# A change to a kernel

A Trainium2 kernel in Tile for eight cores. Each change is traced through the code before it is run; then its result is given, and at the end why.

## The inputs

From the reference program:

~~~python
D_MODEL = 1024
BATCH = 1
SEQ = 256
DEPTH = 4
N_MIXERS = 3
N_A_LAYERS = (DEPTH + 2) // 3
N_B_LAYERS = (DEPTH + 1) // 3
N_C_LAYERS = DEPTH // 3
N_MOD = 9
D_FF = 2816
HEAD_DIM = 64
BLOCK = 128
NORM_EPS = 1e-6
DA_HEADS = D_MODEL // (2 * HEAD_DIM)
DA_V_DIM = 2 * HEAD_DIM
SUBLN_EPS = 1e-5
RW_HEADS = D_MODEL // HEAD_DIM
RW_DECAY_LORA = 64
RW_ICLR_LORA = 64
RW_GATE_LORA = 160
RW_LNX_EPS = 64e-5
SW_Q_HEADS = D_MODEL // HEAD_DIM
SW_KV_HEADS = 2
SW_GROUP = SW_Q_HEADS // SW_KV_HEADS
SW_WINDOW = 128
SW_Q_DIM = SW_Q_HEADS * HEAD_DIM
SW_KV_DIM = SW_KV_HEADS * HEAD_DIM
kernel_name = "hybrid_diffattn_rwkv7_swasink_macaron"
_first_inputs = setup_float32
~~~

The reference program's inputs, by name, type and shape, before any split over the cores:

~~~text
x: bfloat16 [1, 256, 1024]
c: bfloat16 [1, 1024]
norm_g: bfloat16 [4, 3, 1024]
ada_w: bfloat16 [4, 1024, 9216]
ada_b: bfloat16 [4, 9216]
ffn_w_in: bfloat16 [4, 2, 1024, 5632]
ffn_w_out: bfloat16 [4, 2, 2816, 1024]
da_w_qkv: bfloat16 [2, 1024, 3072]
da_w_o: bfloat16 [2, 1024, 1024]
da_q_norm_g: bfloat16 [2, 64]
da_k_norm_g: bfloat16 [2, 64]
da_lambda: bfloat16 [2, 4, 64]
da_subln_g: bfloat16 [2, 128]
rw_mu: bfloat16 [1, 6, 1024]
rw_w_rkv: bfloat16 [1, 3, 1024, 1024]
rw_w_o: bfloat16 [1, 1024, 1024]
rw_decay_w0: bfloat16 [1, 1024]
rw_decay_w1: bfloat16 [1, 1024, 64]
rw_decay_w2: bfloat16 [1, 64, 1024]
rw_iclr_a0: bfloat16 [1, 1024]
rw_iclr_a1: bfloat16 [1, 1024, 64]
rw_iclr_a2: bfloat16 [1, 64, 1024]
rw_gate_g1: bfloat16 [1, 1024, 160]
rw_gate_g2: bfloat16 [1, 160, 1024]
rw_k_k: bfloat16 [1, 1024]
rw_k_a: bfloat16 [1, 1024]
rw_r_k: bfloat16 [1, 16, 64]
rw_lnx_g: bfloat16 [1, 1024]
rw_lnx_b: bfloat16 [1, 1024]
sw_w_qkv: bfloat16 [1, 1024, 1280]
sw_w_o: bfloat16 [1, 1024, 1024]
sw_q_norm_g: bfloat16 [1, 64]
sw_k_norm_g: bfloat16 [1, 64]
sw_sinks: bfloat16 [1, 16]
~~~

## The kernel

This version passes the check below. Parts that the changes do not touch are left out, as marked.

~~~python
import math
import numpy as np
import concourse.bass as bass
import concourse.tile as tile
from concourse import mybir
F32 = mybir.dt.float32
BF = mybir.dt.bfloat16
FH = mybir.dt.float16
AF = mybir.ActivationFunctionType
OP = mybir.AluOpType
AX = mybir.AxisListType
GROUPS = [list(range(8))]
T = 128
ALL = ("core_a", "core_b", "hbm")
KSC = float(2.0 ** 16)
def input_shard_spec():
    return {
        "x": (None, None, ALL),
        "norm_g": (None, None, ALL),
        "ada_w": (None, None, ALL),
        "ada_b": (None, ALL),
        "ffn_w_out": (None, None, ALL, None),
# ... lines 23 to 38 left out
def _const_table():
# ... lines 40 to 42 left out
    def add(name, a):
        nonlocal off
        full = np.zeros((128, a.shape[1]), np.float32)
        full[: a.shape[0]] = a
        cols[name] = (off, a.shape[1])
        parts.append(full)
        off += a.shape[1]
# ... lines 50 to 59 left out
    incl = (j[:, None] <= j[None, :]).astype(np.float32)
    add("amask", np.block([[strict, incl], [strict, incl]]))
    t, s = j[:, None], j[None, :]
    lv = []
# ... lines 64 to 67 left out
    add("lvT", np.concatenate([m.T for m in lv], axis=1))
    return np.concatenate(parts, axis=1).astype(np.float32), cols
def kernel(tc: tile.TileContext, ins: dict, outs: list) -> None:
    nc = tc.nc
    from contextlib import ExitStack
    es = ExitStack()
    V, S, P, PE = nc.vector, nc.scalar, nc.gpsimd, nc.tensor
    cp = es.enter_context(tc.sbuf_pool(name="cp", bufs=1))
    wp = es.enter_context(tc.sbuf_pool(name="wp", bufs=3))
    sb = es.enter_context(tc.sbuf_pool(name="sb", bufs=1))
    pp = es.enter_context(tc.psum_pool(name="pp", bufs=3))
    cnt = [0]
    COMMON = {f"{n}{h}" for n in ("tg", "tu", "fb", "hl", "x2", "ssm", "ssr", "rs", "hn", "msg", "rec", "x", "fe", "hm", "pm", "pr", "y", "xb", "outm") for h in range(2)} | {"modm", "modr"}
    def psum(h=2):
        cnt[0] += 1
        return pp.tile([128, 512], F32, name=f"ps{cnt[0]}", tag=f"ps{h}", bufs=2 if h == 2 else 3)
    cur_pool = [sb]
    def st(shape, dt, tag, bufs=None):
        cnt[0] += 1
        kw = {} if bufs is None else {"bufs": bufs}
        return (sb if tag in COMMON else cur_pool[0]).tile(shape, dt, name=f"{tag}_{cnt[0]}", tag=tag, **kw)
    pid = nc.sync.partition_id()
    vpid = nc.vector.partition_id()
    S.preload_act_table_set("natural_log_exp_and_others")
    hist = []
    SYNC = mybir.DependencyInfo(mybir.DependencyClass.Sync, mybir.DependencyReason.DATA)
    def wload(out, in_, depth=2):
        d = nc.sync.dma_start(out=out, in_=in_)
        if len(hist) >= depth:
            tc.add_manual_dep(d.ins, hist[-depth].ins.name, SYNC, reason="bounded prefetch")
        hist.append(d)
    table, cols = _const_table()
    ctab = nc.inline_tensor(table, name="ctab")
    ct = cp.tile([128, table.shape[1]], F32, name="ct")
    def C(name):
        o, n = cols[name]
        return ct[:, o : o + n]
    R = {}
    tiles = {}
    class Rows:
        def __init__(self, nm, n):
            self.t = cp.tile([n, 128], BF, name=f"rows{nm}")
            self.p = cp.tile([128, n], F32, name=f"prm{nm}")
            self.n, self.nm, self.used = n, nm, 0
        def add(self, eng, name, src, n, dup=False):
            R[name] = (self, self.used)
            for hh in range(2) if dup else (0,):
                dst = self.t[self.used : self.used + n, hh * 64 : hh * 64 + 64] if dup else self.t[self.used : self.used + n, :]
                eng.dma_start(out=dst, in_=src)
            self.used += n
        def finish(self):
            assert self.used == self.n
            ps = pp.tile([128, 128], BF, name=f"pst_{self.nm}", tag="ps2", bufs=2)
            PE.transpose(ps[:, 0 : self.n], self.t[:], identb[0 : self.n, 0 : self.n])
            V.tensor_copy(self.p[:], ps[:, 0 : self.n])
    def PR(name, k=0, n=1):
        r, o = R[name]
        return r.p[:, o + k : o + k + n]
    ra = Rows("a", 56)
    ra.add(nc.sync, "c", ins["c"][0].rearrange("(k p) -> k p", p=128), 8)
    nc.scalar.dma_start(out=ct[:, 0:256], in_=ctab[:, 0:256])
    adaw = {}
    def load_ada(i, depth=2):
        adaw[i] = wp.tile([128, 8, 1152], BF, name=f"adaw{i}", tag="ada", bufs=1)
        src = ins["ada_w"][i].rearrange("(k p) f -> p k f", p=128)
        for k in range(8):
            wload(adaw[i][:, k, :], src[:, k, :], depth)
# ... lines 135 to 137 left out
    xrow = cp.tile([128, 2, 128], BF, name="xrow")
# ... lines 139 to 150 left out
    lamt = cp.tile([128, 2, 4, 64], BF, name="lamt")
# ... lines 152 to 155 left out
    sinkb = cp.tile([128, 2], BF, name="sinkb")
    nc.gpsimd.dma_start(out=sinkb[:], in_=ins["sw_sinks"][0].partition_broadcast(128))
    identb = cp.tile([128, 128], BF, name="identb")
    V.tensor_copy(identb[:], C("ident"))
    kc = cp.tile([128, 8], F32, name="kc")
# ... lines 161 to 163 left out
    def sigmoid(out, in_, bias=None):
        r = slice(0, in_.shape[0])
        S.activation(out, in_, AF.Relu, bias=C40[r] if bias is None else bias)
        S.activation(out, out, AF.Exp, scale=-1.0, bias=C40[r])
        S.activation(out, out, AF.Ln, bias=ONE[r])
        S.activation(out, out, AF.Exp, scale=-1.0)
    ra.finish()
    ce = cp.tile([128, 8], F32, name="ce")
    sigmoid(ce[:], PR("c", 0, 8))
    V.tensor_mul(ce[:], ce[:], PR("c", 0, 8))
    cond = cp.tile([128, 8, 2], BF, name="cond")
    V.tensor_copy(cond[:, :, 0], ce[:])
    V.tensor_sub(cond[:, :, 1], ce[:], cond[:, :, 0])
    coming = {}
    def exchange(out_ap, in_ap, stream, **pat):
        with tc.collective(replica_groups=GROUPS, shared_outs=[out_ap], sems=1, stream=stream) as cc:
            (r,) = cc.sems
            inc = cc.remote_dma_broadcast_einops(out_ap, in_ap, remote_sem=r, **pat)
        assert stream not in coming
        coming[stream] = lambda: cc.wait_inc(r, inc, acquire=[out_ap])
    def arrive(stream):
        coming.pop(stream)()
    def allgather(out_ap, in_ap, pat, stream):
        exchange(out_ap, in_ap, stream, repeat=pat)
    def alltoall(out_ap, in_ap, stream):
        exchange(out_ap, in_ap, stream, rearrange="R p S f -> S p R f")
    MOD = {}
    def do_mod(i):
        ps = psum()
        for b in range(9):
            yield "p", 0.45
            for k in range(8):
                PE.matmul(ps[:, 2 * b : 2 * b + 2], adaw[i][:, k, b * 128 : (b + 1) * 128], cond[:, k, :], start=k == 0, stop=k == 7)
        yield "w", 2.6
        msg = st([128, 9], F32, "modm")
        V.tensor_reduce(msg[:], ps[:, 0:18].rearrange("p (b s) -> p b s", s=2), AX.X, OP.add)
        V.tensor_add(msg[:], msg[:], PR("ada_b", 9 * i, 9))
        rec = st([128, 8, 9], F32, "modr")
        allgather(rec[:], msg[:], "R p b -> S p R b", "C")
        yield "w", 0.6
        arrive("C")
        own = cp.tile([128, 9, 1], F32, name=f"mod{i}")
        view = rec[:].rearrange("p r b -> p (r b)").rearrange("p (j c) -> p j c", c=8)
        V.tensor_copy(own[:], view[:, :, bass.ds(vpid, 1)])
        m = {}
        gsx = cp.tile([128, 6], F32, name=f"gs{i}")
        shb = cp.tile([128, 3, 2, 1], BF, name=f"shb{i}")
        for n in range(3):
            V.tensor_scalar(gsx[:, n : n + 1], own[:, 3 * n + 1, :], 1.0, PR("norm_g", 3 * i + n), OP.add, OP.mult)
            V.tensor_copy(shb[:, n, 0, :], own[:, 3 * n, :])
            V.tensor_tensor(shb[:, n, 1, :], own[:, 3 * n, :], shb[:, n, 0, :], OP.subtract)
            m[n] = (gsx[:, n : n + 1], own[:, 3 * n, :], shb[:, n])
            V.tensor_scalar(gsx[:, 3 + n : 4 + n], own[:, 3 * n + 2, :], 1.0 if n == 1 else 0.5, None, OP.mult)
        m["g"] = [gsx[:, 3 + n : 4 + n] for n in range(3)]
        MOD[i] = m
    W = {}
    ffnbuf = []
    for n in range(2):
        ffnbuf.append((wp.tile([128, 8, 704], BF, name=f"win{n}", bufs=1), wp.tile([128, 3, 1024], BF, name=f"wout{n}", bufs=1)))
        P.memset(ffnbuf[n][1][0:32, 2, :], 0.0)
    def load_ffn(i, j, depth=2):
        win, wo = ffnbuf[(2 * i + j) % 2]
        src = ins["ffn_w_in"][i, j].rearrange("(k p) f -> p k f", p=128)
        for g in range(2):
            for k in range(0, 8, 2):
                wload(win[:, k : k + 2, g * 352 : (g + 1) * 352], src[:, k : k + 2, bass.ds(pid * 352 + g * 2816, 352)], depth)
        for kb in range(2):
            wload(wo[:, kb, :], ins["ffn_w_out"][i, j][kb * 128 : (kb + 1) * 128, :], depth)
        wload(wo[32:128, 2, :], ins["ffn_w_out"][i, j][256:352, :], depth)
        W["ffn", i, j] = (win, wo)
    def kp(ap):
        return ap.rearrange("(k p) f -> p k f", p=128)
    def load_da(j):
        wq = wp.tile([128, 8, 3, 128], BF, name=f"wqkv{j}", tag="wqkv", bufs=1)
        src = kp(ins["da_w_qkv"][j])
        for g in range(3):
            wload(wq[:, :, g, :], src[:, :, bass.ds(pid * 128 + g * 1024, 128)])
        wo = wp.tile([128, 8, 128], BF, name=f"dawo{j}", tag="mixwo", bufs=2)
        wload(wo[:], kp(ins["da_w_o"][j]))
        W["da", j] = (wq, wo)
    def load_rw(w1, wt):
        wr = wt.tile([128, 3, 8, 128], BF, name="wrkv")
        for n in range(3):
            wload(wr[:, n], kp(ins["rw_w_rkv"][0, n]))
        wl = wt.tile([128, 8, 288], BF, name="wlora")
# ... lines 249 to 251 left out
        w2 = w1.tile([128, 4, 128], BF, name="wl2")
# ... lines 253 to 256 left out
        wo = wp.tile([128, 8, 128], BF, name="rwwo", tag="mixwo", bufs=2)
        wload(wo[:], kp(ins["rw_w_o"][0]))
        W['rwprep'] = lambda: rw_prep(w1, wt, wr, wl, w2, wo)
    def rw_prep(w1, wt, wr, wl, w2, wo):
        cur = w1.tile([128, 3, 8, 128], FH, name="wcur")
        prv = w1.tile([128, 3, 8, 128], FH, name="wprv")
        mu = PR("mu", 0, 48).rearrange("p (n k) -> p n k", k=8)
        def mub(n, w):
            return mu[:, n, :].unsqueeze(2).broadcast_to([128, 8, w])
        tmp = wt.tile([128, 8, 160], F32, name="wtmp")
        tmp2 = wt.tile([128, 8, 160], F32, name="wtmp2")
# ... lines 268 to 272 left out
        lcur = w1.tile([128, 8, 288], FH, name="lcur")
        lprv = w1.tile([128, 8, 288], FH, name="lprv")
        lol = w1.tile([128, 2, 8, 64], FH, name="lol")
# ... lines 276 to 285 left out
    def load_sw():
        wq = wp.tile([128, 8, 3, 128], BF, name="wqkvs", tag="wqkv", bufs=1)
        src = kp(ins["sw_w_qkv"][0])
        wload(wq[:, :, 0, :], src[:, :, bass.ds(pid * 128, 128)])
        kv = nc.sync.snap(pid // 4)
        for g in range(2):
            for d in range(2):
                wload(wq[:, :, 1 + g, d * 64 : d * 64 + 64], src[:, :, bass.ds(kv * 64 + (1024 + 128 * g), 64)])
        wo = wp.tile([128, 8, 128], BF, name="swwo", tag="mixwo", bufs=2)
        wload(wo[:], kp(ins["sw_w_o"][0]))
        W["sw"] = (wq, wo)
    def rsqrt(out, in_, scale, eps):
        S.activation(out, in_, AF.Ln, scale=scale, bias=eps)
        S.activation(out, out, AF.Exp, scale=-0.5)
    def split2(dst_hi, dst_lo, src):
        S.copy(dst_hi, src)
        V.tensor_tensor(dst_lo, src, dst_hi, OP.subtract)
    HN = ["A", "B"]
    mixpool = lambda nm: tc.sbuf_pool(name=nm, bufs=1, reuse_waits="tile")
    def ss_exchange(h, x2):
        yield "p", 0.3
        ps = psum(h)
        PE.matmul(ps[0:1, 0:T], C("ones")[:, 0:1], x2[:], start=True, stop=True)
        yield "w", 2.4
        sm = st([1, T], F32, f"ssm{h}")
        V.tensor_copy(sm[:], ps[0:1, 0:T])
        sr = st([8, T], F32, f"ssr{h}")
        allgather(sr[:], sm[:], "R p f -> S (R p) f", "s" + HN[h])
        yield "p", 0.3
        arrive("s" + HN[h])
        ps2 = psum(h)
        PE.matmul(ps2[:, 0:T], C("ones")[0:8, :], sr[:], start=True, stop=True)
        rs = st([128, T], F32, f"rs{h}")
        rsqrt(rs[:], ps2[:, 0:T], 1.0 / 1024, EPS6)
        return rs
    def post_norm_exchange(h, x, mod, dt, split):
        gs, sh, shb = mod
        ns = 2 if split else 1
        msg = st([128, ns, T + 1], dt, f"msg{h}")
        V.tensor_scalar(msg[:, 0, 0:T], x, gs, None, OP.mult)
        x2 = st([128, T], F32, f"x2{h}")
        S.activation(x2[:], x, AF.Square)
        if split:
            V.scalar_tensor_tensor(msg[:, 1, 0:T], x, gs, msg[:, 0, 0:T], OP.mult, OP.subtract)
            V.tensor_copy(msg[:, :, T : T + 1], shb)
        else:
            V.tensor_copy(msg[:, 0, T : T + 1], sh)
        rec = st([128, 8, ns, T + 1], dt, f"rec{h}")
        allgather(rec[:].rearrange("p r s f -> p r (s f)"), msg[:].rearrange("p s f -> p (s f)"), "R p f -> S p R f", HN[h])
        yield "w", 0.4
        rs = yield from ss_exchange(h, x2)
        arrive(HN[h])
        return rec, rs
    def norm_exchange(h, x, mod, dt, prevcol):
        gs, sh, _ = mod
        x2 = st([128, T], F32, f"x2{h}")
        S.activation(x2[:], x, AF.Square)
        yield "w", 0.4
        rs = yield from ss_exchange(h, x2)
        yield "w", 4.0
        hn = st([128, T], F32, f"hn{h}")
        V.tensor_tensor(hn[:], x, rs[:], OP.mult)
        msg = st([128, 2, T + 1], dt, f"msg{h}")
        V.tensor_scalar(hn[:], hn[:], gs, sh, OP.mult, OP.add)
        split2(msg[:, 0, 1:], msg[:, 1, 1:], hn[:])
        if prevcol is None:
            V.memset(msg[:, :, 0:1], 0.0)
        else:
            V.tensor_copy(msg[:, :, 0:1], prevcol)
        rec = st([128, 8, 2, T + 1], dt, f"rec{h}")
        allgather(rec[:].rearrange("p r s f -> p r (s f)"), msg[:].rearrange("p s f -> p (s f)"), "R p f -> S p R f", HN[h])
        return msg, rec
    def out_proj(h, o_f32, wo, x, g):
        msg = st([128, 2, T], BF, f"msg{h}")
        split2(msg[:, 0, :], msg[:, 1, :], o_f32)
        rec = st([128, 8, 2, T], BF, f"rec{h}")
        allgather(rec[:].rearrange("p r s f -> p r (s f)"), msg[:].rearrange("p s f -> p (s f)"), "R p f -> S p R f", HN[h])
        yield "w", 2.6
        yield "p", 1.1
        arrive(HN[h])
        ps = psum(h)
        for k in range(8):
            for s in range(2):
                PE.matmul(ps[:, 0:T], wo[:, k, :], rec[:, k, s, :], start=k == 0 and s == 0, stop=k == 7 and s == 1)
        xn = st([128, T], F32, f"x{h}", bufs=3)
        V.scalar_tensor_tensor(xn[:], ps[:, 0:T], g, x, OP.mult, OP.add)
        yield "w", 0.3
        return xn[:]
    def scaled(h, ps, rs, n, dst):
        V.tensor_tensor(dst, ps[:, 0 : n * (T + 1)].rearrange("p (n f) -> p n f", n=n)[:, :, 0:T], rs[:].unsqueeze(1).broadcast_to([128, n, T]), OP.mult)
    def shcol(ps, n):
        return ps[:, 0 : n * (T + 1)].rearrange("p (n f) -> p n f", n=n)[:, :, T]
    def ffn(h, i, j, x, split):
        mod = MOD[i][2 * j]
        g = MOD[i]["g"][2 * j]
        win, wo = W["ffn", i, j]
        ns = 2 if split else 1
        rec, rs = yield from post_norm_exchange(h, x, mod, BF, split)
        pg, pu = psum(h), psum(h)
        T1 = T + 1
        fb = st([128, 9], F32, f"fb{h}")
        e = st([128, 3, T], F32, f"fe{h}")
        for (pt, base) in ((pg, 0), (pu, 352)):
            for m, c0 in enumerate((0, 128, 224)):
                yield "p", 0.6 * ns
                for k in range(8):
                    for s in range(ns):
                        PE.matmul(pt[:, m * T1 : (m + 1) * T1], win[:, k, base + c0 : base + c0 + 128], rec[:, k, s, :], start=k == 0 and s == 0, stop=k == 7 and s == ns - 1)
            if base == 0:
                tg = st([128, 3, T], F32, f"tg{h}")
                scaled(h, pg, rs, 3, tg[:])
                V.tensor_copy(fb[:, 0:3], shcol(pg, 3))
                V.tensor_scalar(fb[:, 3:6], shcol(pg, 3), 40.0, None, OP.add)
                for m in range(3):
                    sigmoid(e[:, m], tg[:, m], fb[:, 3 + m : 4 + m])
        tu = st([128, 3, T], F32, f"tu{h}")
        scaled(h, pu, rs, 3, tu[:])
        V.tensor_copy(fb[:, 6:9], shcol(pu, 3))
        hm = st([128, ns, 384], BF, f"hm{h}")
        for m in range(3):
            V.scalar_tensor_tensor(e[:, m], tg[:, m], fb[:, m : m + 1], e[:, m], OP.add, OP.mult)
            if split:
                V.scalar_tensor_tensor(e[:, m], tu[:, m], fb[:, 6 + m : 7 + m], e[:, m], OP.add, OP.mult)
                split2(hm[:, 0, m * T : (m + 1) * T], hm[:, 1, m * T : (m + 1) * T], e[:, m])
            else:
                V.scalar_tensor_tensor(hm[:, 0, m * T : (m + 1) * T], tu[:, m], fb[:, 6 + m : 7 + m], e[:, m], OP.add, OP.mult)
        yield "w", 1.4 if split else 1.0
        dt = F32 if split else BF
        msg = st([128, 8, T], dt, f"pm{h}", bufs=1)
        for q in range(2):
            py = psum(h)
            for m in range(4):
                yield "p", 0.25 * ns
                for kb in range(3):
                    for s in range(ns):
                        PE.matmul(py[:, m * T : (m + 1) * T], wo[:, kb, (4 * q + m) * 128 : (4 * q + m + 1) * 128], hm[:, s, kb * T : (kb + 1) * T], start=kb == 0 and s == 0, stop=kb == 2 and s == ns - 1)
            dst = msg[:, 4 * q : 4 * q + 4, :].rearrange("p a f -> p (a f)")
            (S.copy if q == 0 else V.tensor_copy)(dst, py[:, :])
        done("ffn", i, j)
        rc = st([128, 8, T], dt, f"pr{h}", bufs=1)
        alltoall(rc[:], msg[:], HN[h])
        yield "w", 3.4 if split else 2.4
        xn = st([128, T], F32, f"x{h}", bufs=3)
        if split:
            arrive(HN[h])
            y = st([128, T], F32, f"y{h}")
            V.tensor_reduce(y[:], rc[:].rearrange("p r f -> p f r"), AX.X, OP.add)
            V.scalar_tensor_tensor(xn[:], y[:], g, x, OP.mult, OP.add)
            yield "w", 1.5
        else:
            yield "p", 0.6
            arrive(HN[h])
            ps = psum(h)
            for r in range(8):
                PE.matmul(ps[:, 0:T], identb[:], rc[:, r, :], start=r == 0, stop=r == 7)
            V.scalar_tensor_tensor(xn[:], ps[:, 0:T], g, x, OP.mult, OP.add)
            yield "w", 0.3
        return xn[:]
    def qknorm(h, t3, gq, gk):
        qk = t3[:, 0:2, :].rearrange("p n f -> p (n f)")
        sq = st([128, 2 * T], F32, f"sq{h}")
        S.activation(sq[:], qk, AF.Square)
        yield "w", 0.5
        yield "p", 0.5
        pm = psum(h)
        PE.matmul(pm[:, 0 : 2 * T], C("bones"), sq[:], start=True, stop=True)
        rs = st([128, 2 * T], F32, f"qrs{h}")
        rsqrt(rs[:], pm[:, 0 : 2 * T], 1.0, EPS6)
        yield "w", 1.2
        qz = st([128, 2, T], F32, f"qz{h}")
        V.memset(qz[64:128, 0, :], 0.0)
        V.memset(qz[0:64, 1, :], 0.0)
        for c in range(2):
            a = slice(64 * c, 64 * c + 64)
            V.scalar_tensor_tensor(qz[a, c, :], t3[a, 0, :], gq[a], rs[a, 0:T], OP.mult, OP.mult)
        kn = st([128, T], F32, f"kn{h}")
        V.scalar_tensor_tensor(kn[:], t3[:, 1, :], gk, rs[:, T : 2 * T], OP.mult, OP.mult)
        yield "w", 0.5
        return qz, kn
    def pe_t(h, dst, src, eng):
        ps = psum(h)
        PE.transpose(ps[:, 0:128], src, C("ident"))
        if eng is S:
            S.copy(dst, ps[:, 0:128])
        else:
            eng.tensor_copy(dst, ps[:, 0:128])
    LAM = {}
    def do_lam(j, li):
        pr = cp.tile([128, 2, 64], F32, name=f"lp{j}")
        for a in range(2):
            V.tensor_tensor(pr[:, a, :], lamt[:, j, 2 * a, :], lamt[:, j, 2 * a + 1, :], OP.mult)
        s2 = cp.tile([128, 2], F32, name=f"ls{j}")
        V.tensor_reduce(s2[:], pr[:], AX.X, OP.add)
        S.activation(s2[:], s2[:], AF.Exp)
        nl = cp.tile([128, 2], F32, name=f"nl{j}")
        V.tensor_tensor(nl[:, 0:1], s2[:, 1:2], s2[:, 0:1], OP.subtract)
        V.tensor_scalar(nl[:, 0:1], nl[:, 0:1], -li, None, OP.add)
        V.tensor_scalar(nl[:, 1:2], PR("subln", j), 1.0 - li, None, OP.mult)
        LAM[j] = nl
    KV = {}
    def qkv(h, i, x, wq, dt, split):
        ns = 2 if split else 1
        rec, rs = yield from post_norm_exchange(h, x, MOD[i][1], dt, split)
        pq = psum(h)
        T1 = T + 1
        for g in range(3):
            yield "p", 0.6 * ns
            for k in range(8):
                for s in range(ns):
                    PE.matmul(pq[:, g * T1 : (g + 1) * T1], wq[:, k, g, :], rec[:, k, s, :], start=k == 0 and s == 0, stop=k == 7 and s == ns - 1)
        t3 = st([128, 3, T], F32, f"t3{h}")
        scaled(h, pq, rs, 3, t3[:])
        tb = st([128, 3], F32, f"tb{h}")
        V.tensor_copy(tb[:], shcol(pq, 3))
        V.tensor_tensor(t3[:], t3[:], tb[:].unsqueeze(2).broadcast_to([128, 3, T]), OP.add)
        yield "w", 1.2
        return t3
    def da(h, i, x, split):
        j = i // 3
        wq, wo = W["da", j]
        t3 = yield from qkv(h, i, x, wq, BF, split)
        qz, kn = yield from qknorm(h, t3, PR("daq", j), PR("dak", j))
        yield "p", 0.3
        vt = st([128, 128], F32, f"vt{h}")
        pe_t(h, vt[:], t3[:, 2, :], S)
        KV["da", j, h] = (kn, vt)
        yield "g", lambda: ("da", j, 0) in KV
        blocks = [KV["da", j, hh] for hh in range(h + 1)]
        nk = 128 * len(blocks)
# ... lines 515 to 525 left out
        sm = st([128, 8], F32, f"smx{h}")
# ... lines 527 to 544 left out
        po = psum(h)
# ... lines 546 to 551 left out
        pm = psum(h)
        PE.matmul(pm[:, 0:T], C("ones"), sq[:], start=True, stop=True)
        rs = st([128, T], F32, f"ors{h}")
        rsqrt(rs[:], pm[:, 0:T], 1.0 / 128, EPS5)
        yield "w", 0.8
        o = st([128, T], F32, f"of{h}")
        V.scalar_tensor_tensor(o[:], po[:, 0:T], LAM[j][:, 1:2], rs[:], OP.mult, OP.mult)
        xn = yield from out_proj(h, o[:], wo, x, MOD[i]["g"][1])
        return xn
    def swa(h, i, x):
        wq, wo = W["sw"]
# ... lines 563 to 565 left out
        ps = psum(h)
# ... lines 567 to 571 left out
        KV["sw", h] = (kn, vz)
        yield "g", lambda: ("sw", 0) in KV
        blocks = [KV["sw", hh] for hh in range(h + 1)]
        nk = 128 * len(blocks)
# ... lines 576 to 582 left out
        for c in range(2):
            if h:
                V.tensor_tensor(sc[:, c, 0:128], pv[:, c, 0:128], C("pmask"), OP.add)
            V.tensor_tensor(sc[:, c, nk - 128 : nk], pv[:, c, nk - 128 : nk], C("cmask"), OP.add)
        sm = st([128, 12], F32, f"swm{h}")
        V.tensor_reduce(sm[:, 0:2], sc[:], AX.X, OP.max)
        V.scalar_tensor_tensor(sm[:, 0:2], sm[:, 0:2], 0.125, sinkb[:], OP.mult, OP.max)
        V.tensor_scalar(sm[:, 2:4], sm[:, 0:2], -1.0, None, OP.mult)
        yield "w", 1.8
        for c in range(2):
            S.activation(sc[:, c, :], sc[:, c, :], AF.Exp, scale=0.125, bias=sm[:, 2 + c : 3 + c], accum_out=sm[:, 4 + c : 5 + c])
        V.tensor_tensor(sm[:, 6:8], sinkb[:], sm[:, 0:2], OP.subtract)
        S.activation(sm[:, 6:8], sm[:, 6:8], AF.Exp)
        yield "w", 1.0
        V.tensor_tensor(sm[:, 6:8], sm[:, 6:8], sm[:, 4:6], OP.add)
        V.reciprocal(sm[:, 8:10], sm[:, 6:8])
        aT = st([128, 2, len(blocks), 128], F32, f"saT{h}")
        for c in range(2):
            V.tensor_scalar(sc[:, c, :], sc[:, c, :], sm[:, 8 + c : 9 + c], None, OP.mult)
        yield "w", 0.8
        for c in range(2):
            yield "p", 0.3 * len(blocks)
            for b in range(len(blocks)):
                pe_t(h, aT[:, c, b, :], sc[:, c, b * 128 : (b + 1) * 128], S if b else V)
        yield "w", 0.4
        yield "p", 0.6 * len(blocks)
        po = psum(h)
# ... lines 610 to 616 left out
        xn = yield from out_proj(h, o[:], wo, x, MOD[i]["g"][1])
        return xn
    RW = {}
    def rwkv(h, i, x):
        cur, prv, lcur, lprv, lol, w2, wo = W["rw"]
        yield "g", lambda: h == 0 or "prev" in RW
        msg, rec = yield from norm_exchange(h, x, MOD[i][1], FH, RW.get("prev"))
        if h == 0:
            pcol = cp.tile([128, 2, 1], FH, name="rwprev")
            V.tensor_copy(pcol[:], msg[:, :, T : T + 1])
            RW["prev"] = pcol[:]
            ng = cp.tile([128, 3], F32, name="rwneg")
            V.tensor_scalar(ng[:, 0:1], PR("rw_decay_w0"), 40.0, None, OP.add)
            V.tensor_scalar(ng[:, 1:2], PR("rw_iclr_a0"), 40.0, None, OP.add)
            V.tensor_scalar(ng[:, 2:3], PR("rw_k_a"), -1.0, 1.0, OP.mult, OP.add)
            s0 = cp.tile([128, 128], F32, name="rws0")
            V.memset(s0[:], 0.0)
            RW["neg"] = ng
            RW["S"] = {0: s0[:]}
        ng = RW["neg"]
        cu = slice(1, T + 1)
        pv = slice(0, T)
        yield "w", 2.4
        arrive(HN[h])
        pl2 = psum(h)
        pl = pl2[:, 3 * T : 4 * T]
        for k in range(8):
            if k % 2 == 0:
                yield "p", 0.7
            for q, (wt, wlo, sl) in enumerate(((lcur, lol[:, 0], cu), (lprv, lol[:, 1], pv))):
                PE.matmul(pl[0:64, 0:T], wt[:, k, 0:64], rec[:, k, 0, sl], start=k == 0 and q == 0, stop=False)
                PE.matmul(pl[0:64, 0:T], wt[:, k, 0:64], rec[:, k, 1, sl], start=False, stop=False)
                PE.matmul(pl[0:64, 0:T], wlo[:, k, :], rec[:, k, 0, sl], start=False, stop=k == 7 and q == 1)
        th = st([64, T], F32, f"rw_th{h}")
        V.tensor_scalar(th[:], pl[0:64, 0:T], 2.0, None, OP.mult)
# ... lines 652 to 655 left out
        for mo, c0, cw in ((0, 64, 64), (1, 128, 128), (2, 256, 32)):
            yield "p", 1.1
            for k in range(8):
                PE.matmul(pl2[0:cw, mo * T : (mo + 1) * T], lcur[:, k, c0 : c0 + cw], rec[:, k, 0, cu], start=k == 0, stop=False)
                PE.matmul(pl2[0:cw, mo * T : (mo + 1) * T], lprv[:, k, c0 : c0 + cw], rec[:, k, 0, pv], start=False, stop=k == 7)
            if mo == 0:
                al = st([64, T], F32, f"x2{h}")
                V.tensor_copy(al[:], pl2[0:64, 0:T])
                split2(ths[:, 1, 0, :], ths[:, 1, 1, :], al[:])
        gg = st([128, 2, T], F32, f"fe{h}")
        ggb = st([128, 2, T], FH, f"rw_ggb{h}")
        pr = psum(h)
        for n in range(3):
            yield "p", 1.1
            for k in range(8):
                PE.matmul(pr[:, n * T : (n + 1) * T], cur[:, n, k, :], rec[:, k, 0, cu], start=k == 0, stop=False)
                PE.matmul(pr[:, n * T : (n + 1) * T], prv[:, n, k, :], rec[:, k, 0, pv], start=False, stop=k == 7)
            if n == 0:
                pd = psum(h)
                for q in range(2):
                    for s in range(2):
                        PE.matmul(pd[:, q * T : (q + 1) * T], w2[0:64, q, :], ths[:, q, s, :], start=s == 0, stop=s == 1)
                wa = st([128, 2, T], F32, f"tg{h}")
                for q in range(2):
                    sigmoid(wa[:, q, :], pd[:, q * T : (q + 1) * T], ng[:, q : q + 1])
# ... lines 681 to 683 left out
                rf = st([128, 2, T], F32, f"rf{h}")
                S.copy(rf[:, 0, :], pr[:, 0:T])
            if n == 1:
                kr = st([128, T], F32, f"y{h}")
                S.copy(kr[:], pr[:, T : 2 * T])
                kk = st([128, 2, T], F32, f"rw_kk{h}")
                V.tensor_scalar(kk[:, 0, :], kr[:], PR("rw_k_k"), None, OP.mult)
                S.activation(kk[:, 1, :], kk[:, 0, :], AF.Square)
        vx = st([128, 64 + T], F32, f"vx{h}")
        V.memset(vx[:, 0:64], 0.0)
        S.copy(vx[:, 64:], pr[:, 2 * T : 3 * T])
        yield "p", 0.5
        PE.matmul(pd[:, 2 * T : 3 * T], w2[:, 2, :], ggb[:, 0, :], start=True, stop=False)
# ... lines 697 to 700 left out
        PE.matmul(pk[:, 0:T], C("bones"), kk[:, 1, :], start=True, stop=True)
        lw = st([128, T], F32, f"rs{h}")
        V.tensor_scalar(lw[:], wa[:, 0, :], -math.exp(-0.5), None, OP.mult)
        a = wa[:, 1, :]
        L = st([128, 2, T], F32, f"hm{h}")
# ... lines 706 to 708 left out
        V.tensor_tensor(L[:, 1, :], L[:, 0, :], lw[:], OP.subtract)
        Pm = st([128, 3, T], F32, f"tu{h}")
        S.activation(Pm[:, 0:2, :], L[:], AF.Exp)
        S.activation(Pm[:, 2, :], L[:, 0, :], AF.Exp, scale=-1.0)
        yield "w", 1.4
        kn = st([128, T], F32, f"hn{h}")
        V.tensor_scalar(kn[:], pk[:, 0:T], 64.0, 1e-24, OP.mult, OP.max)
        S.activation(kn[:], kn[:], AF.Ln, scale=KSC)
# ... lines 717 to 722 left out
        ar = st([128, 2, 2, 64], F32, f"ar{h}")
        bk = st([128, 2, 2, 64], F32, f"bk{h}")
        def ch(ap):
            return ap.rearrange("p (c t) -> p c t", c=2)
        V.scalar_tensor_tensor(ar[:, :, 0, :], ch(kk[:, 0, :]), -1.0, ch(Pm[:, 1, :]), OP.mult, OP.mult)
        V.tensor_tensor(kk[:, 1, :], kk[:, 0, :], a, OP.mult)
        V.tensor_tensor(bk[:, :, 0, :], ch(kk[:, 1, :]), ch(Pm[:, 2, :]), OP.mult)
        V.tensor_tensor(bk[:, :, 1, :], ch(kf[:]), ch(Pm[:, 2, :]), OP.mult)
        V.tensor_tensor(ar[:, :, 1, :], ch(rf[:, 0, :]), ch(Pm[:, 0, :]), OP.mult)
        bz = st([128, 2, 2, 128], F32, f"pm{h}")
        V.memset(bz[64:128, 0], 0.0)
        V.memset(bz[0:64, 1], 0.0)
        for hd in range(2):
            rr = slice(64 * hd, 64 * hd + 64)
            S.copy(bz[rr, hd].rearrange("p c f -> p (c f)"), bk[rr].rearrange("p c s t -> p (c s t)"))
        yield "w", 1.6
        yield "p", 1.0
        arf = [ar[:, c].rearrange("p s t -> p (s t)") for c in range(2)]
        pa = psum(h)
        for hd in range(2):
            for c in range(2):
                q = hd * 2 + c
                PE.matmul(pa[:, q * 128 : (q + 1) * 128], bz[:, hd, c, :], arf[c], start=True, stop=True)
        AT = st([128, 4, 128], F32, f"pr{h}")
        V.tensor_tensor(AT[:], pa[:, :].rearrange("p (q f) -> p q f", q=4), C("amask").unsqueeze(1).broadcast_to([128, 4, 128]), OP.mult)
        yield "p", 0.6
        pn = psum(h)
        for hd in range(2):
            for c in range(2):
                q = hd * 2 + c
                PE.matmul(pn[0:64, q * 64 : (q + 1) * 64], ar[:, c, 0, :], bz[:, hd, c, 0:64], start=True, stop=True)
        def b4(ap):
            return ap.unsqueeze(1).broadcast_to([64, 4, 64])
        id4 = b4(C("ident")[0:64, 0:64])
        X = st([64, 4, 64], F32, f"rw_X{h}", bufs=2)
        XT = st([64, 4, 64], F32, f"XT{h}", bufs=2)
        V.tensor_tensor(X[:], pn[0:64, 0:256].rearrange("p (q f) -> p q f", q=4), b4(C("m2")[0:64, :]), OP.mult)
        V.tensor_tensor(X[:], X[:], id4, OP.add)
        NT = {}
        def ntl(l):
            NT[l] = st([64, 4, 64], F32, f"rw_NT{h}", bufs=2)
            V.tensor_tensor(NT[l][:], AT[0:64, :, 0:64], b4(C("lvT")[0:64, l * 64 : (l + 1) * 64]), OP.mult)
        ntl(0)
        V.tensor_tensor(XT[:], NT[0][:], id4, OP.add)
# ... lines 767 to 769 left out
        for l in range(1, 6):
# ... lines 771 to 776 left out
            Y = st([64, 4, 64], F32, f"rw_Y{h}")
# ... lines 778 to 784 left out
            if l < 5:
# ... lines 786 to 789 left out
                X = Xn
            V.tensor_tensor(XTn[:].rearrange("p q f -> p (q f)"), XT[:].rearrange("p q f -> p (q f)"), p2[0:64, 256:512], OP.add)
            XT = XTn
            yield "w", 0.6
            if l in (2, 3):
# ... lines 795 to 808 left out
                V0[c], SAV[c], BT[c] = v0, sv, bt
        yield "g", lambda: h in RW["S"]
        Sst = RW["S"][h]
        po = psum(h)
        for c in range(2):
# ... lines 814 to 816 left out
            for hd in range(2):
                PE.matmul(pw[0:64, hd * 64 : hd * 64 + 64], AT[:, hd * 2 + c, 0:64], V0[c][:, hd * 64 : hd * 64 + 64], start=False, stop=hd == 1)
            wsb = st([64, 128], F32, f"rw_th{h}")
            V.tensor_copy(wsb[:], pw[0:64, 0:128])
# ... lines 821 to 846 left out
        pm = psum(h)
# ... lines 848 to 857 left out
        rs = st([128, T], F32, f"rs{h}")
# ... lines 859 to 861 left out
        yield "w", 0.8
        V.tensor_tensor(o[:], o[:], rs[:], OP.mult)
        V.tensor_scalar(o[:], o[:], PR("rw_lnx_g"), PR("rw_lnx_b"), OP.mult, OP.add)
        V.tensor_tensor(o[:], o[:], bn[:], OP.add)
        V.tensor_tensor(o[:], o[:], gt[:], OP.mult)
        xn = yield from out_proj(h, o[:], wo, x, MOD[i]["g"][1])
        return xn
    counts = {}
    hooks = {}
    background = []
    mixes = {}
    def done(*key):
        counts[key] = counts.get(key, 0) + 1
        if counts[key] == 2 and key in hooks:
            hooks[key]()
    def open_mix(i):
        if i not in mixes:
            mixes[i] = ExitStack()
            cur_pool[0] = mixes[i].enter_context(mixpool(f"mix{i}"))
    rwst = ExitStack()
    rwt_st = ExitStack()
    def close_mix(i):
# ... lines 884 to 886 left out
        if i == 0:
            rwp = rwst.enter_context(mixpool("rww"))
            rwt = rwt_st.enter_context(mixpool("rwt"))
            load_rw(rwp, rwt)
            def prep():
                yield "w", 6.0
                yield from W["rwprep"]()
                rwt_st.close()
                W["rwready"] = True
            background.append(prep())
    def after_ffn0(i):
        if i == 3:
            return
        def bg():
            yield from do_mod(i + 1)
            if i < 2:
                load_ada(i + 2)
# ... lines 904 to 910 left out
    for i in range(4):
        hooks["ffn", i, 0] = lambda i=i: after_ffn0(i)
        hooks["mix", i] = lambda i=i: close_mix(i)
        if i < 3:
            hooks["ffn", i, 1] = lambda i=i: load_ffn(i + 1, 1)
    def half(h):
        pst = pp.tile([128, 128], BF, name=f"pstx{h}", tag=f"ps{h}", bufs=3)
# ... lines 918 to 921 left out
        for i in range(4):
            yield "g", lambda i=i: i in MOD and ("ffn", i, 0) in W
            x = yield from ffn(h, i, 0, x, i <= 1)
            yield "g", lambda i=i: i == 0 or (counts.get(("mix", i - 1)) == 2 and "rwready" in W)
            open_mix(i)
            if i % 3 == 0:
                x = yield from da(h, i, x, i == 0)
            elif i == 1:
                yield "g", lambda: "rw" in W
                x = yield from rwkv(h, i, x)
            else:
                x = yield from swa(h, i, x)
            done("mix", i)
            yield "g", lambda i=i: ("ffn", i, 1) in W
            x = yield from ffn(h, i, 1, x, i == 0)
        xb = st([128, T], BF, f"xb{h}")
        V.tensor_copy(xb[:], x)
        yield "w", 0.3
        yield "p", 0.2
        pst = pp.tile([128, 128], BF, name=f"psto{h}", tag=f"ps{h}", bufs=3)
        PE.transpose(pst[:], xb[:], identb[:])
        om = st([128, 128], BF, f"outm{h}")
        V.tensor_copy(om[:], pst[:])
        orr = st([128, 8, 128], BF, f"pr{h}")
        allgather(orr[:], om[:], "R p f -> S p R f", HN[h])
        yield "w", 1.5
        arrive(HN[h])
        nc.sync.dma_start(out=outs[0][0, h * 128 : (h + 1) * 128, :].rearrange("t (r f) -> t r f", r=8), in_=orr[:])
    class Stream:
        def __init__(self, gen, t):
            self.gen, self.t, self.live = gen, t, True
            self.nxt = ("w", 0.0)
        def step(self):
            try:
                self.nxt = next(self.gen)
            except StopIteration:
                self.live = False
    load_ffn(0, 0, 4)
    load_da(0)
    ET = mybir.EngineType
    with tc.manual_schedule(engines={ET.PE, ET.DVE, ET.Activation, ET.Pool}):
        rb.finish()
        do_lam(0, 0.8 - 0.6)
# ... lines 965 to 972 left out
        while any(s.live for s in main):
            bgs = [s for s in bgs if s.live]
            while background:
                bgs.append(Stream(background.pop(0), now + 1.0))
            best = None
            for s in main + bgs:
                if not s.live:
                    continue
                kind, d = s.nxt
                if kind == "g":
                    if not d():
                        continue
                    s.t = max(s.t, now)
                    s.nxt = (kind, d) = ("w", 0.0)
                start = max(s.t, pe_free) if kind == "p" else s.t
                if best is None or start < best[0]:
                    best = (start, s)
# ... lines 990 to 995 left out
            s.step()
    es.close()
~~~

## The check

Each version is built for the chip and then run in the instruction-level simulator with its race detector on. The run must end, and the outputs must be finite and agree with the reference within bounds. A version can fail by a data race, a semaphore race, a deadlock, NaN or inf, wrong values, a read of memory that it has not written, or a refusal by the build. The simulator fills memory that was never written with NaN and refuses most reads of bytes that still belong to an earlier tile. Tile gives a tile its slot at its first write; tiles of one tag take their slots in the order in which the code first writes them, while other ready work may be reordered; a deadlock over slots is found when the kernel is built.

## Change 1, to the kernel above

~~~diff
--- before.py
+++ after.py
@@ -77,7 +77,7 @@
     sb = es.enter_context(tc.sbuf_pool(name="sb", bufs=1))
     pp = es.enter_context(tc.psum_pool(name="pp", bufs=3))
     cnt = [0]
-    COMMON = {f"{n}{h}" for n in ("tg", "tu", "fb", "hl", "x2", "ssm", "ssr", "rs", "hn", "msg", "rec", "x", "fe", "hm", "pm", "pr", "y", "xb", "outm") for h in range(2)} | {"modm", "modr"}
+    COMMON = {f"{n}{h}" for n in ("omsg", "tg", "tu", "fb", "hl", "x2", "ssm", "ssr", "rs", "hn", "msg", "rec", "x", "fe", "hm", "pm", "pr", "y", "xb", "outm") for h in range(2)} | {"modm", "modr"}
     def psum(h=2):
         cnt[0] += 1
         return pp.tile([128, 512], F32, name=f"ps{cnt[0]}", tag=f"ps{h}", bufs=2 if h == 2 else 3)
@@ -174,19 +174,24 @@
     cond = cp.tile([128, 8, 2], BF, name="cond")
     V.tensor_copy(cond[:, :, 0], ce[:])
     V.tensor_sub(cond[:, :, 1], ce[:], cond[:, :, 0])
+    recbuf = [cp.tile([128, 8 * 2 * (T + 1)], BF, name=f"recbuf{h}") for h in range(2)]
+    prbuf = [cp.tile([128, 8 * T], F32, name=f"prbuf{h}") for h in range(2)]
+    ssbuf = [cp.tile([8, T], F32, name=f"ssbuf{h}") for h in range(2)]
+    modbuf = cp.tile([128, 8, 9], F32, name="modbuf")
+    NX = 78
+    cc = es.enter_context(
+        tc.collective(replica_groups=GROUPS, shared_outs=[t[:] for t in recbuf + prbuf + ssbuf + [modbuf]], sems=NX, stream="x")
+    )
+    used = [0]
     coming = {}
-    def exchange(out_ap, in_ap, stream, **pat):
-        with tc.collective(replica_groups=GROUPS, shared_outs=[out_ap], sems=1, stream=stream) as cc:
-            (r,) = cc.sems
-            inc = cc.remote_dma_broadcast_einops(out_ap, in_ap, remote_sem=r, **pat)
-        assert stream not in coming
-        coming[stream] = lambda: cc.wait_inc(r, inc, acquire=[out_ap])
-    def arrive(stream):
-        coming.pop(stream)()
-    def allgather(out_ap, in_ap, pat, stream):
-        exchange(out_ap, in_ap, stream, repeat=pat)
-    def alltoall(out_ap, in_ap, stream):
-        exchange(out_ap, in_ap, stream, rearrange="R p S f -> S p R f")
+    def send(key, out_ap, in_ap, **pat):
+        sem = cc.sems[used[0]]
+        used[0] += 1
+        inc = cc.remote_dma_broadcast_einops(out_ap, in_ap, remote_sem=sem, **pat)
+        coming[key] = (sem, inc, out_ap)
+    def arrive(key):
+        sem, inc, out_ap = coming.pop(key)
+        cc.wait_inc(sem, inc, acquire=[out_ap])
     MOD = {}
     def do_mod(i):
         ps = psum()
@@ -198,8 +203,8 @@
         msg = st([128, 9], F32, "modm")
         V.tensor_reduce(msg[:], ps[:, 0:18].rearrange("p (b s) -> p b s", s=2), AX.X, OP.add)
         V.tensor_add(msg[:], msg[:], PR("ada_b", 9 * i, 9))
-        rec = st([128, 8, 9], F32, "modr")
-        allgather(rec[:], msg[:], "R p b -> S p R b", "C")
+        rec = modbuf
+        send("C", rec[:], msg[:], repeat="R p b -> S p R b")
         yield "w", 0.6
         arrive("C")
         own = cp.tile([128, 9, 1], F32, name=f"mod{i}")
@@ -302,6 +307,13 @@
         V.tensor_tensor(dst_lo, src, dst_hi, OP.subtract)
     HN = ["A", "B"]
     mixpool = lambda nm: tc.sbuf_pool(name=nm, bufs=1, reuse_waits="tile")
+    def room(buf, dt, ns, f):
+        ap = buf[:].bitcast(dt)
+        return ap[:, 0 : 8 * ns * f].rearrange("p (r s f) -> p r s f", r=8, s=ns)
+    def gather(key, h, buf, msg, dt, ns, f):
+        rec = room(buf, dt, ns, f)
+        send(f"{key}{h}", rec.rearrange("p r s f -> p r (s f)"), msg[:].rearrange("p s f -> p (s f)"), repeat="R p f -> S p R f")
+        return rec
     def ss_exchange(h, x2):
         yield "p", 0.3
         ps = psum(h)
@@ -309,10 +321,10 @@
         yield "w", 2.4
         sm = st([1, T], F32, f"ssm{h}")
         V.tensor_copy(sm[:], ps[0:1, 0:T])
-        sr = st([8, T], F32, f"ssr{h}")
-        allgather(sr[:], sm[:], "R p f -> S (R p) f", "s" + HN[h])
+        sr = ssbuf[h]
+        send(f"s{h}", sr[:], sm[:], repeat="R p f -> S (R p) f")
         yield "p", 0.3
-        arrive("s" + HN[h])
+        arrive(f"s{h}")
         ps2 = psum(h)
         PE.matmul(ps2[:, 0:T], C("ones")[0:8, :], sr[:], start=True, stop=True)
         rs = st([128, T], F32, f"rs{h}")
@@ -330,11 +342,10 @@
             V.tensor_copy(msg[:, :, T : T + 1], shb)
         else:
             V.tensor_copy(msg[:, 0, T : T + 1], sh)
-        rec = st([128, 8, ns, T + 1], dt, f"rec{h}")
-        allgather(rec[:].rearrange("p r s f -> p r (s f)"), msg[:].rearrange("p s f -> p (s f)"), "R p f -> S p R f", HN[h])
+        rec = gather("z", h, recbuf[h], msg, dt, ns, T + 1)
         yield "w", 0.4
         rs = yield from ss_exchange(h, x2)
-        arrive(HN[h])
+        arrive(f"z{h}")
         return rec, rs
     def norm_exchange(h, x, mod, dt, prevcol):
         gs, sh, _ = mod
@@ -352,17 +363,14 @@
             V.memset(msg[:, :, 0:1], 0.0)
         else:
             V.tensor_copy(msg[:, :, 0:1], prevcol)
-        rec = st([128, 8, 2, T + 1], dt, f"rec{h}")
-        allgather(rec[:].rearrange("p r s f -> p r (s f)"), msg[:].rearrange("p s f -> p (s f)"), "R p f -> S p R f", HN[h])
-        return msg, rec
+        return msg, gather("z", h, recbuf[h], msg, dt, 2, T + 1)
     def out_proj(h, o_f32, wo, x, g):
-        msg = st([128, 2, T], BF, f"msg{h}")
+        msg = st([128, 2, T], BF, f"omsg{h}")
         split2(msg[:, 0, :], msg[:, 1, :], o_f32)
-        rec = st([128, 8, 2, T], BF, f"rec{h}")
-        allgather(rec[:].rearrange("p r s f -> p r (s f)"), msg[:].rearrange("p s f -> p (s f)"), "R p f -> S p R f", HN[h])
+        rec = gather("y", h, prbuf[h], msg, BF, 2, T)
         yield "w", 2.6
         yield "p", 1.1
-        arrive(HN[h])
+        arrive(f"y{h}")
         ps = psum(h)
         for k in range(8):
             for s in range(2):
@@ -382,6 +390,8 @@
         ns = 2 if split else 1
         rec, rs = yield from post_norm_exchange(h, x, mod, BF, split)
         pg, pu = psum(h), psum(h)
+        dt = F32 if split else BF
+        rc = room(prbuf[h], dt, 1, T)[:, :, 0, :]
         T1 = T + 1
         fb = st([128, 9], F32, f"fb{h}")
         e = st([128, 3, T], F32, f"fe{h}")
@@ -410,7 +420,6 @@
             else:
                 V.scalar_tensor_tensor(hm[:, 0, m * T : (m + 1) * T], tu[:, m], fb[:, 6 + m : 7 + m], e[:, m], OP.add, OP.mult)
         yield "w", 1.4 if split else 1.0
-        dt = F32 if split else BF
         msg = st([128, 8, T], dt, f"pm{h}", bufs=1)
         for q in range(2):
             py = psum(h)
@@ -422,19 +431,18 @@
             dst = msg[:, 4 * q : 4 * q + 4, :].rearrange("p a f -> p (a f)")
             (S.copy if q == 0 else V.tensor_copy)(dst, py[:, :])
         done("ffn", i, j)
-        rc = st([128, 8, T], dt, f"pr{h}", bufs=1)
-        alltoall(rc[:], msg[:], HN[h])
+        send(f"y{h}", rc, msg[:], rearrange="R p S f -> S p R f")
         yield "w", 3.4 if split else 2.4
         xn = st([128, T], F32, f"x{h}", bufs=3)
         if split:
-            arrive(HN[h])
+            arrive(f"y{h}")
             y = st([128, T], F32, f"y{h}")
-            V.tensor_reduce(y[:], rc[:].rearrange("p r f -> p f r"), AX.X, OP.add)
+            V.tensor_reduce(y[:], rc.rearrange("p r f -> p f r"), AX.X, OP.add)
             V.scalar_tensor_tensor(xn[:], y[:], g, x, OP.mult, OP.add)
             yield "w", 1.5
         else:
             yield "p", 0.6
-            arrive(HN[h])
+            arrive(f"y{h}")
             ps = psum(h)
             for r in range(8):
                 PE.matmul(ps[:, 0:T], identb[:], rc[:, r, :], start=r == 0, stop=r == 7)
@@ -637,7 +645,7 @@
         cu = slice(1, T + 1)
         pv = slice(0, T)
         yield "w", 2.4
-        arrive(HN[h])
+        arrive(f"z{h}")
         pl2 = psum(h)
         pl = pl2[:, 3 * T : 4 * T]
         for k in range(8):
@@ -729,7 +737,8 @@
         V.tensor_tensor(bk[:, :, 0, :], ch(kk[:, 1, :]), ch(Pm[:, 2, :]), OP.mult)
         V.tensor_tensor(bk[:, :, 1, :], ch(kf[:]), ch(Pm[:, 2, :]), OP.mult)
         V.tensor_tensor(ar[:, :, 1, :], ch(rf[:, 0, :]), ch(Pm[:, 0, :]), OP.mult)
-        bz = st([128, 2, 2, 128], F32, f"pm{h}")
+        bzat = st([128, 8, 128], F32, f"pm{h}")
+        bz = bzat[:, 0:4, :].rearrange("p (a b) f -> p a b f", a=2)
         V.memset(bz[64:128, 0], 0.0)
         V.memset(bz[0:64, 1], 0.0)
         for hd in range(2):
@@ -743,8 +752,8 @@
             for c in range(2):
                 q = hd * 2 + c
                 PE.matmul(pa[:, q * 128 : (q + 1) * 128], bz[:, hd, c, :], arf[c], start=True, stop=True)
-        AT = st([128, 4, 128], F32, f"pr{h}")
-        V.tensor_tensor(AT[:], pa[:, :].rearrange("p (q f) -> p q f", q=4), C("amask").unsqueeze(1).broadcast_to([128, 4, 128]), OP.mult)
+        AT = bzat[:, 4:8, :]
+        V.tensor_tensor(AT, pa[:, :].rearrange("p (q f) -> p q f", q=4), C("amask").unsqueeze(1).broadcast_to([128, 4, 128]), OP.mult)
         yield "p", 0.6
         pn = psum(h)
         for hd in range(2):
@@ -942,11 +951,11 @@
         PE.transpose(pst[:], xb[:], identb[:])
         om = st([128, 128], BF, f"outm{h}")
         V.tensor_copy(om[:], pst[:])
-        orr = st([128, 8, 128], BF, f"pr{h}")
-        allgather(orr[:], om[:], "R p f -> S p R f", HN[h])
+        orr = room(prbuf[h], BF, 1, 128)[:, :, 0, :]
+        send(f"y{h}", orr, om[:], repeat="R p f -> S p R f")
         yield "w", 1.5
-        arrive(HN[h])
-        nc.sync.dma_start(out=outs[0][0, h * 128 : (h + 1) * 128, :].rearrange("t (r f) -> t r f", r=8), in_=orr[:])
+        arrive(f"y{h}")
+        nc.sync.dma_start(out=outs[0][0, h * 128 : (h + 1) * 128, :].rearrange("t (r f) -> t r f", r=8), in_=orr)
     class Stream:
         def __init__(self, gen, t):
             self.gen, self.t, self.live = gen, t, True
~~~

### Trace

1. The hunks in order.
 - `COMMON` gains `omsg0/1`.
 - `recbuf`, `prbuf`, `ssbuf` and `modbuf` become fixed tiles in `cp`. One `tc.collective(... sems=NX, stream="x")` with `NX = 78` replaces a collective per exchange. `send`/`arrive` take one semaphore per exchange, keyed by name.
 - `do_mod` receives into `modbuf`.
 - `room` and `gather` make views of the fixed buffers.
 - `ss_exchange` uses `ssbuf[h]`; both norm exchanges use `recbuf[h]` (key `z`); `out_proj` uses `prbuf[h]` (key `y`) and tag `omsg`.
 - `ffn` receives its all-to-all in `prbuf[h]`.
 - In `rwkv`, `bz` and `AT` share one `pm{h}` tile.
 - The final gather `orr` lands in `prbuf[h]`.

2. Semaphore count. `do_mod` runs for i = 0..3: 4 sends. Each `ffn` sends z, s, y: 3 × 8 calls × 2 halves... the calls are 4 layers × 2 = 8 per half, so 48. Each mixer sends z, s, y: 4 × 2 × 3 = 24. The final gather sends 2. The sum is 4 + 48 + 24 + 2 = 78 = `NX`; the last index is 77. Each semaphore serves one exchange, so no wait can be met by another exchange's increments. The Trainium skill gives 256 hardware semaphores per core, so 78 alone is within the hardware; how many the builder keeps back is not printed.

3. Keys. Is `coming[key]` overwritten while pending? `z{h}` is popped before `y{h}` is sent, and `s{h}` is popped inside `ss_exchange`. `"C"` is popped before the next `do_mod`, since modulation i+1 starts after both halves pass `done("ffn", i, 0)`, which needs `MOD[i]`. No overwrite occurs.

4. Shapes. The largest z is 8·2·129 = 2064 two-byte elements, exactly `recbuf`; the fp16 view has the same width. `out_proj` needs 8·2·128 = 2048 bf16, which `prbuf` (1024 fp32) holds. The split all-to-all needs 8·128 = 1024 fp32, an exact fit. The final gather needs 1024 bf16. `rec[:, k, s, :]` and `rc[:, r, :]` index views of the same rank as before. All are in range.

5. Space. `rec` at 4128 bytes, `pr` at 4096, `ssr` at 512 and `modr` at 288 move from `sb` to `cp` at the same sizes. `omsg` adds 2 × 512 bytes. Growth is about 1 KiB; the total cannot be formed because of lines left out.

6. `bzat` is [128, 8, 128]. `bz` is slices 0..3, viewed as (2, 2), and `AT` is slices 4..7. The memsets and copies write `bz` on both partition halves before the `pa` matmuls. `AT` is fully written by one VectorE multiply with `pa` as its only PSUM input. The next printed user of `pm{h}` is the `ffn` after the mixer, after the last `AT` read. Lines 767 to 808 are left out in part; nothing printed conflicts.

7. Which waits left with the per-exchange collective? Before, every exchange opened a `tc.collective` naming its own output in `shared_outs`, which is where peers agree that the destination may be written. Now that happens once, for all buffers. From then on only the messages themselves can tell a sender that a peer has finished reading. The local dependency tracking on `out_ap` covers this core's readers, not a peer's.

8. `recbuf[h]` across cores: may core A send z(n+1) while core B still reads z(n)? A's z(n+1) needs `x`, hence the arrival of y(n) from every core. B's y(n) is computed from all matmuls over its `rec`: `pg` and `pu` feed `hm`, which feeds `py`; in a mixer, `pq` or the `pl2`/`pr` products feed `o`. B's read is therefore before B's y(n), which is before A's z(n+1). Ordered.

9. `ssbuf[h]`: B reads `sr` into `rs`, and `rs` enters `scaled` (or `hn` in `norm_exchange`), which feeds B's y(n). A's s(n+1) follows the arrival of y(n). Ordered. `modbuf`: B's `own` copy feeds its `msg` for z of layer i. A's modulation i+1 matmuls are emitted after both halves' matmuls over that z on the in-order TensorE queue, and their result feeds the send. Ordered.

10. `prbuf[h]` in the body: B reads y(n) into `xn`; `xn` feeds B's z and s; A waits for those before its own y(n+1). First trip: ffn(0,0) fp32 all-to-all, then z and s of `da`, then `out_proj` y. A middle trip: `swa` y, then z and s of ffn(2,1), then its y. Each pair has a z and s between. Ordered.

11. `prbuf[h]` at the last trip. ffn(3,1) has `split` false: `send(f"y{h}", rc, ...)`, `arrive`, then eight matmuls read `rc[:, r, :]` into `ps`, giving `xn`. Next come `V.tensor_copy(xb[:], x)`, a transpose, `om`, and `send(f"y{h}", orr, om[:], ...)`. `orr` is the bf16 [128, 8, 128] view: the same 2048 bytes per partition as `rc`. No z or s exchange lies between.

12. Is A's final send ordered after B's read of `rc`? A has waited only for the all-to-all blocks to reach A. B's block left B before B read its own `rc`. Say B is slow, waiting for core 7's block: A, holding all of its own eight blocks, writes its output into B's slot `r = A`, which B's matmul has not read yet. No semaphore runs from that read to A.

13. Can the other half supply the order? A would have to wait for something that B sends after B's read of `rc` for that half. For the half that ends last, the z, s and all-to-all messages of both halves are already sent. The other half's final gather would have to be sent by B after this read and waited for at A before its own final send; no printed line asks for that, and `arrive` there leads only to an output DMA. The order is missing.

14. Weighing. Counts, views, the `bzat` layout and the steady-state reuse of all four buffers hold. The fault is the final gather into `prbuf[h]` straight after the last all-to-all: a remote write against a peer's TensorE read of the same bytes, with nothing ordering them. Wrong values could also follow on some timings, but a race detector should meet the unordered pair first. The residual doubt is an unseen handshake inside each broadcast. The forecast is a data race.

Verdict before the run: it fails with a data race (chance of passing: 14 in 100).

### Result

The version failed with a data race.

~~~text
concourse.bass_interp.WorkerRaceCondition: Worker process crashed during simulation: 1 (exit code 1), 2 (exit code 1), 3 (exit code 1), 4 (exit code 1), 5 (exit code 1), 6 (exit code 1), 7 (exit code 1), 8 (exit code 1)
Worker 1 raised bass_rust.RaceCondition: Multi-core race on prbuf0_176: prior op issued by core 0, current op issued by core 1 (detected on core 0)
WRITE(prbuf0_176) without proper synchronization with prior op READ(prbuf0_176) which is core 0 PE instruction #5155, but this WRITE is only synchronized with core 0 PE instructions through #5151.
Prior Instruction I-4937 :  PE Matmult out=[dt.float32@ps614_4935_set:[[512, 128], [1, 128]]] in=[dt.bfloat16@prbuf0_176_set+128:[[2048, 128], [1, 128]], dt.bfloat16@identb_153_set:[[128, 128], [1, 128]]] start_tensor_calc=False stop_tensor_calc=False tile_size=(128, 128) tile_position=(0, 0) ldweights=False  layer=timed_kernel
Current Instruction I-4962 :  PL RemoteDMABroadcastHostgenTriggerAnt wait:S[DVE_88]>=650 out=[dt.bfloat16@prbuf0_176_set:[[2048, 128], [1, 1024]]] in=[dt.bfloat16@outm0_617_4960_set:[[128, 128], [1, 128]]] contiguous_bytes=256 remote_sem=171 remote_sem_name=collective_70_88 local_sem_update=SyncUpdate(sync_type='semaphore', id=202, ant_name='DMAHOSTGEN3_88', update_mode='sem-add-imm', update_value=16, update_reg=None) src_stride_d=0 src_stride_i=262144 src_stride_j=0 dst_stride_s=256 dst_stride_i=262144 dst_stride_j=0 dim_i=128 dim_j=1 dst_shared=False cce=0 cce_dtype=0 replica_group_size=8 po [cut]
Prior Instruction Traceback:
File "kernel.py", line 1005, in kernel
s.step()
File "kernel.py", line 965, in step
self.nxt = next(self.gen)
File "kernel.py", line 945, in half
x = yield from ffn(h, i, 1, x, i == 0)
File "kernel.py", line 448, in ffn
PE.matmul(ps[:, 0:T], identb[:], rc[:, r, :], start=r == 0, stop=r == 7)
~~~

## Trying a fix

Steps 11 and 12 found it. The matmul I-4937 on core 0 reads `rc[:, 1, :]` at `prbuf0_176+128`; core 1's final `send`, I-4962, writes that slot. `recbuf[h]` supplies the missing order: its last peer reads precede the all-to-all that the sender awaited.

~~~diff
--- before.py
+++ after.py
@@ -952,5 +952,5 @@
         om = st([128, 128], BF, f"outm{h}")
         V.tensor_copy(om[:], pst[:])
-        orr = room(prbuf[h], BF, 1, 128)[:, :, 0, :]
+        orr = room(recbuf[h], BF, 1, 128)[:, :, 0, :]
         send(f"y{h}", orr, om[:], repeat="R p f -> S p R f")
         yield "w", 1.5
~~~

Each peer reads `rec` of ffn(3,1) before sending its all-to-all block, and `om` needs all eight blocks, so the final write follows every such read in both halves. The view takes 1024 of 2064 bf16 elements; space and the 78 semaphores stay unchanged. The output DMA still acquires `orr`. Remaining risk is a later fault or wrong values hidden by this race, since the run never reached its end; that weighs little. Chance of passing: 90 in 100.

The patched version passed the check.

The run confirms that with `orr` in `recbuf[h]` the check meets no race in either half, and that the outputs agree with the reference; the patched version was not run on a chip. The patch cures the fault. It adds no wait and gives up neither an overlap nor a part of the change: the fixed buffers, the single collective and the 78 semaphores stay. No other printed place needs mending.

## Why change 1 failed

A send with `repeat=` or `rearrange=` pushes into every receiver's buffer. This is settled from the tools' source, as is that `cc.wait_inc` orders only this core's accesses. So within one collective, where no handshake stands between, the push must be ordered after a peer's last read by a message that the peer sent after that read, awaited by the sender directly or through a chain of other cores' messages. Before the change each exchange opened its own collective, which likely gave the peers' agreement.

On a chip the same hazard is real (not run): if core 0 is still waiting for another core's block, core 1's output can overwrite slot 1 before the matmul reads it.

The trace in hindsight. Steps 11 and 12 decided it, and they hold. The `swa` part of the 24 and the `do_mod(0)` call within the 4 rest on left-out lines. Step 13 argues from the half that ends last, while the message names half 0; which half ends last is not printed. Step 7's view of the old per-exchange collective is likely but not printed. The patched version settles steps 2, 5, 6, 8, 9 and 10 for the check, since it keeps those lines and passes; it also puts the final gather behind the order that step 8 found for `recbuf[h]`.

To carry over. When per-exchange collectives become fixed receive buffers under one collective, check for each consecutive pair of pushes into a buffer that the later push is ordered after the receiver's last read, by a message the receiver sent after it and the sender awaited, directly or through other cores, above all at the final exchange.
